# Decayed keys for the delta-rule state update built during the gram stage, kept in a shared base buffer, with the fill schedule retuned

A Trainium2 kernel in Tile, reviewed for correctness before it was run.

## The reference

~~~python
import math
import jax, jax.numpy as jnp
from jax import lax
import numpy as np
D_MODEL = 1024
BATCH = 1
SEQ = 512
DEPTH = 1
CHUNK = 64
QBLOCK = 128
PLE_DIM = 256
N_BRANCH = 4
GDN_HEADS = 4
GDN_HEAD_DIM = 128
GDN_WIDTH = GDN_HEADS * GDN_HEAD_DIM
GDN_CONV = 4
CONV_WIDTH = D_MODEL // 2
CONV_K = 31
SB_HEADS = 8
SB_HEAD_DIM = 64
SB_WIDTH = SB_HEADS * SB_HEAD_DIM
FOX_HEADS = 8
FOX_HEAD_DIM = 64
FOX_WIDTH = FOX_HEADS * FOX_HEAD_DIM
BRANCH_WIDTH = 512
ALPHA = (2 * DEPTH) ** 0.25
BETA = (8 * DEPTH) ** -0.25
EPS = 1e-5
SIZES = ([GDN_WIDTH] * 4 + [GDN_HEADS, GDN_HEADS]
         + [2 * CONV_WIDTH, CONV_WIDTH]
         + [SB_WIDTH] * 4
         + [FOX_WIDTH] * 4 + [FOX_HEADS]
         + [N_BRANCH * D_MODEL])
PROJ_WIDTH = sum(SIZES)
SPLIT_POINTS = [sum(SIZES[:i + 1]) for i in range(len(SIZES) - 1)]
kernel_name = "hybrid_gdn_conformer_stickbreak_fox_encoder"
def layer_norm(x, g, b):
    xf = x.astype(jnp.float32)
    mu = jnp.mean(xf, axis=-1, keepdims=True)
    var = jnp.mean(jnp.square(xf - mu), axis=-1, keepdims=True)
    return ((xf - mu) * lax.rsqrt(var + EPS) * g.astype(jnp.float32) + b.astype(jnp.float32)).astype(x.dtype)
def rms_norm(x, g):
    xf = x.astype(jnp.float32)
    return xf * lax.rsqrt(jnp.mean(jnp.square(xf), axis=-1, keepdims=True) + EPS) * g.astype(jnp.float32)
def l2_normalize(x):
    xf = x.astype(jnp.float32)
    return xf * lax.rsqrt(jnp.sum(jnp.square(xf), axis=-1, keepdims=True) + 1e-6)
def causal_dwconv(x, w):
    k_width, c = w.shape
    xp = jnp.pad(x, ((0, 0), (k_width - 1, 0), (0, 0)))
    return lax.conv_general_dilated(xp, w[:, None, :].astype(x.dtype), window_strides=(1,), padding='VALID',
                                    dimension_numbers=('NWC', 'WIO', 'NWC'), feature_group_count=c)
def gated_delta_rule(q, k, v, g, beta):
    B, T, H, dk = q.shape
    dv = v.shape[-1]
    n = T // CHUNK
    f32 = jnp.float32
    def chunks(a):
        a = a.astype(f32).reshape((B, n, CHUNK, H) + a.shape[3:])
        return jnp.moveaxis(a, 3, 1)
    qc = chunks(q) * dk ** -0.5
    kc, vc, bc = chunks(k), chunks(v), chunks(beta)
    gc = jnp.cumsum(chunks(g), axis=-1)
    idx = jnp.arange(CHUNK)
    incl = idx[:, None] >= idx[None, :]
    strict = idx[:, None] > idx[None, :]
    decay = jnp.where(incl, jnp.exp(jnp.where(incl, gc[..., :, None] - gc[..., None, :], 0.0)), 0.0)
    kb = kc * bc[..., None]
    lower = jnp.where(strict, jnp.einsum('bhncd,bhnsd->bhncs', kb, kc) * decay, 0.0)
    eye = jnp.eye(CHUNK, dtype=f32)
    rhs = jnp.concatenate([vc * bc[..., None], kb * jnp.exp(gc)[..., None]], axis=-1)
    sol = lax.linalg.triangular_solve(eye + lower, rhs, left_side=True, lower=True, unit_diagonal=True)
    u, w = sol[..., :dv], sol[..., dv:]
    a_qk = jnp.einsum('bhncd,bhnsd->bhncs', qc, kc) * decay
    q_dec = qc * jnp.exp(gc)[..., None]
    k_dec = kc * jnp.exp(gc[..., -1:] - gc)[..., None]
    g_last = jnp.exp(gc[..., -1])
    def step(S, xs):
        a_i, q_i, u_i, w_i, k_i, gl = xs
        v_new = u_i - jnp.einsum('bhck,bhkv->bhcv', w_i, S)
        o = jnp.einsum('bhck,bhkv->bhcv', q_i, S) + jnp.einsum('bhcs,bhsv->bhcv', a_i, v_new)
        S = S * gl[..., None, None] + jnp.einsum('bhck,bhcv->bhkv', k_i, v_new)
        return S, o
    xs = tuple(jnp.moveaxis(a, 2, 0) for a in (a_qk, q_dec, u, w, k_dec, g_last))
    _, o = lax.scan(step, jnp.zeros((B, H, dk, dv), f32), xs)
    return o.transpose(1, 0, 3, 2, 4).reshape(B, T, H, dv)
def stick_breaking_attention(q, k, v):
    B, T, H, d = q.shape
    nb = T // QBLOCK
    scale = d ** -0.5
    kh = k.transpose(0, 2, 1, 3)
    vh = v.transpose(0, 2, 1, 3)
    qb = q.reshape(B, nb, QBLOCK, H, d).transpose(1, 0, 3, 2, 4)
    kpos = jnp.arange(T)
    def block(args):
        qi, i = args
        qpos = i * QBLOCK + jnp.arange(QBLOCK)
        mask = kpos[None, :] < qpos[:, None]
        z = jnp.einsum('bhqd,bhsd->bhqs', qi, kh).astype(jnp.float32) * scale
        log_beta = jax.nn.log_sigmoid(z)
        log_rest = jnp.where(mask, jax.nn.log_sigmoid(-z), 0.0)
        between = lax.cumsum(log_rest, axis=3, reverse=True) - log_rest
        att = jnp.where(mask, jnp.exp(log_beta + between), 0.0)
        return jnp.einsum('bhqs,bhsd->bhqd', att, vh.astype(jnp.float32)).astype(q.dtype)
    o = lax.map(block, (qb, jnp.arange(nb)))
    return o.transpose(1, 0, 3, 2, 4).reshape(B, T, H, d)
def forgetting_attention(q, k, v, log_f):
    B, T, H, d = q.shape
    nb = T // QBLOCK
    scale = d ** -0.5
    F = jnp.cumsum(log_f.astype(jnp.float32), axis=1).transpose(0, 2, 1)
    kh = k.transpose(0, 2, 1, 3)
    vh = v.transpose(0, 2, 1, 3)
    qb = q.reshape(B, nb, QBLOCK, H, d).transpose(1, 0, 3, 2, 4)
    Fq = F.reshape(B, H, nb, QBLOCK).transpose(2, 0, 1, 3)
    kpos = jnp.arange(T)
    def block(args):
        qi, fi, i = args
        qpos = i * QBLOCK + jnp.arange(QBLOCK)
        z = jnp.einsum('bhqd,bhsd->bhqs', qi, kh).astype(jnp.float32) * scale
        z = z + fi[..., :, None] - F[:, :, None, :]
        z = jnp.where(kpos[None, :] <= qpos[:, None], z, -jnp.inf)
        att = jax.nn.softmax(z, axis=-1)
        return jnp.einsum('bhqs,bhsd->bhqd', att, vh.astype(jnp.float32)).astype(q.dtype)
    o = lax.map(block, (qb, Fq, jnp.arange(nb)))
    return o.transpose(1, 0, 3, 2, 4).reshape(B, T, H, d)
def hybrid_layer(x, p_i, w_in, b_gate, conv_qkv, a_log, dt_bias, gdn_norm, conv_dw, conv_dw_bias,
                 conv_ln_g, conv_ln_b, forget_bias, w_branch, w_out, w_ple, w_ple_gate, b_ple_gate,
                 ln_g, ln_b):
    B, T, _ = x.shape
    dt = x.dtype
    proj = x @ w_in
    (qA, kA, vA, zA, aA, bA, glu, zB, qC, kC, vC, zC,
     qD, kD, vD, zD, fD, gates) = jnp.split(proj, SPLIT_POINTS, axis=-1)
    qkvA = jax.nn.silu(causal_dwconv(jnp.concatenate([qA, kA, vA], axis=-1), conv_qkv))
    qA, kA, vA = jnp.split(qkvA, 3, axis=-1)
    qA = l2_normalize(qA.reshape(B, T, GDN_HEADS, GDN_HEAD_DIM))
    kA = l2_normalize(kA.reshape(B, T, GDN_HEADS, GDN_HEAD_DIM))
    vA = vA.reshape(B, T, GDN_HEADS, GDN_HEAD_DIM)
    gA = -jnp.exp(a_log.astype(jnp.float32)) * jax.nn.softplus(aA.astype(jnp.float32) + dt_bias.astype(jnp.float32))
    betaA = jax.nn.sigmoid(bA.astype(jnp.float32))
    oA = gated_delta_rule(qA, kA, vA, gA, betaA)
    yA = rms_norm(oA, gdn_norm).reshape(B, T, GDN_WIDTH).astype(dt) * jax.nn.silu(zA)
    g_lin, g_gate = jnp.split(glu, 2, axis=-1)
    hB = g_lin * jax.nn.sigmoid(g_gate)
    hB = causal_dwconv(hB, conv_dw) + conv_dw_bias
    hB = jax.nn.silu(layer_norm(hB, conv_ln_g, conv_ln_b))
    yB = hB * jax.nn.silu(zB)
    oC = stick_breaking_attention(qC.reshape(B, T, SB_HEADS, SB_HEAD_DIM),
                                  kC.reshape(B, T, SB_HEADS, SB_HEAD_DIM),
                                  vC.reshape(B, T, SB_HEADS, SB_HEAD_DIM))
    yC = oC.reshape(B, T, SB_WIDTH) * jax.nn.silu(zC)
    log_f = jax.nn.log_sigmoid(fD.astype(jnp.float32) + forget_bias.astype(jnp.float32))
    oD = forgetting_attention(qD.reshape(B, T, FOX_HEADS, FOX_HEAD_DIM),
                              kD.reshape(B, T, FOX_HEADS, FOX_HEAD_DIM),
                              vD.reshape(B, T, FOX_HEADS, FOX_HEAD_DIM), log_f)
    yD = oD.reshape(B, T, FOX_WIDTH) * jax.nn.silu(zD)
    gate = jax.nn.sigmoid(gates + b_gate).reshape(B, T, N_BRANCH, D_MODEL)
    merged = gate[:, :, 0] * (yA @ w_branch[0])
    merged = merged + gate[:, :, 1] * (yB @ w_branch[1])
    merged = merged + gate[:, :, 2] * (yC @ w_branch[2])
    merged = merged + gate[:, :, 3] * (yD @ w_branch[3])
    mix = merged @ w_out
    r = ALPHA * x + mix
    r = r + jax.nn.sigmoid(r @ w_ple_gate + b_ple_gate) * (p_i @ w_ple)
    return layer_norm(r, ln_g, ln_b)
def setup_inputs(seed: int = 0) -> dict:
    key = jax.random.key(seed)
    ks = jax.random.split(key, 24)
    f32 = jnp.float32
    def nrm(k, shape, s):
        return jax.random.normal(k, shape, f32) * s
    dt_init = jnp.exp(jax.random.uniform(ks[6], (DEPTH, GDN_HEADS), f32, math.log(1e-3), math.log(1e-1)))
    return {
        "x": nrm(ks[0], (BATCH, SEQ, D_MODEL), 1.0),
        "p": nrm(ks[1], (DEPTH, BATCH, SEQ, PLE_DIM), 1.0),
        "w_in": nrm(ks[2], (DEPTH, D_MODEL, PROJ_WIDTH), D_MODEL ** -0.5),
        "b_gate": nrm(ks[3], (DEPTH, N_BRANCH * D_MODEL), 0.02),
        "conv_qkv": nrm(ks[4], (DEPTH, GDN_CONV, 3 * GDN_WIDTH), GDN_CONV ** -0.5),
        "a_log": jnp.log(jax.random.uniform(ks[5], (DEPTH, GDN_HEADS), f32, 1.0, 16.0)),
        "dt_bias": dt_init + jnp.log(-jnp.expm1(-dt_init)),
        "gdn_norm": 1.0 + nrm(ks[7], (DEPTH, GDN_HEAD_DIM), 0.02),
        "conv_dw": nrm(ks[8], (DEPTH, CONV_K, CONV_WIDTH), CONV_K ** -0.5),
        "conv_dw_bias": nrm(ks[9], (DEPTH, CONV_WIDTH), 0.02),
        "conv_ln_g": 1.0 + nrm(ks[10], (DEPTH, CONV_WIDTH), 0.02),
        "conv_ln_b": nrm(ks[11], (DEPTH, CONV_WIDTH), 0.02),
        "forget_bias": 2.0 + nrm(ks[12], (DEPTH, FOX_HEADS), 0.5),
        "w_branch": nrm(ks[13], (DEPTH, N_BRANCH, BRANCH_WIDTH, D_MODEL), BETA * BRANCH_WIDTH ** -0.5),
        "w_out": nrm(ks[14], (DEPTH, D_MODEL, D_MODEL), BETA * D_MODEL ** -0.5),
        "w_ple": nrm(ks[15], (DEPTH, PLE_DIM, D_MODEL), PLE_DIM ** -0.5),
        "w_ple_gate": nrm(ks[16], (DEPTH, D_MODEL, D_MODEL), D_MODEL ** -0.5),
        "b_ple_gate": nrm(ks[17], (DEPTH, D_MODEL), 0.02),
        "ln_g": 1.0 + nrm(ks[18], (DEPTH, D_MODEL), 0.02),
        "ln_b": nrm(ks[19], (DEPTH, D_MODEL), 0.02),
    }
def reference(x, p, w_in, b_gate, conv_qkv, a_log, dt_bias, gdn_norm, conv_dw, conv_dw_bias,
              conv_ln_g, conv_ln_b, forget_bias, w_branch, w_out, w_ple, w_ple_gate, b_ple_gate,
              ln_g, ln_b):
    for i in range(DEPTH):
        x = hybrid_layer(x, p[i], w_in[i], b_gate[i], conv_qkv[i], a_log[i], dt_bias[i], gdn_norm[i],
                         conv_dw[i], conv_dw_bias[i], conv_ln_g[i], conv_ln_b[i], forget_bias[i],
                         w_branch[i], w_out[i], w_ple[i], w_ple_gate[i], b_ple_gate[i], ln_g[i], ln_b[i])
    return x
_first_inputs = setup_inputs
def setup_inputs(seed=0):
    import zlib
    import numpy as np
    out = dict(_first_inputs(seed))
    spreads = {}
    factors = {'b_gate': 8.0,
     'a_log': 8.0,
     'gdn_norm': 60.783,
     'conv_dw_bias': 8.0,
     'conv_ln_g': 52.93,
     'conv_ln_b': 52.524,
     'forget_bias': 58.968,
     'b_ple_gate': 23.627,
     'ln_g': 8.487,
     'ln_b': 8.276}
    for name, (base, spread) in spreads.items():
        noise = np.random.default_rng([zlib.crc32(name.encode()), seed]).standard_normal(out[name].shape)
        drawn = base * np.exp(spread * noise) if base else spread * noise
        out[name] = __import__('jax').numpy.asarray(drawn.astype(out[name].dtype))
    for name, factor in factors.items():
        out[name] = (out[name] * factor).astype(out[name].dtype)
    return out
_narrow_inputs = setup_inputs
def setup_inputs(seed=0):
    out = dict(_narrow_inputs(seed))
    wider = {'gdn_norm': 4.62,
     'conv_ln_g': 4.41,
     'conv_ln_b': 4.34,
     'b_ple_gate': 7.55,
     'ln_g': 3.27,
     'ln_b': 3.28}
    for name, times in wider.items():
        mean = out[name].mean()
        out[name] = (mean + times * (out[name] - mean)).astype(out[name].dtype)
    return out
_drawn_inputs = setup_inputs
def setup_inputs(seed=0):
    import zlib
    import numpy as np
    out = dict(_drawn_inputs(seed))
    spreads = {}
    factors = {}
    for name, (base, spread) in spreads.items():
        noise = np.random.default_rng([zlib.crc32(name.encode()), seed]).standard_normal(out[name].shape)
        drawn = base * np.exp(spread * noise) if base else spread * noise
        out[name] = __import__('jax').numpy.asarray(drawn.astype(out[name].dtype))
    for name, factor in factors.items():
        out[name] = (out[name] * factor).astype(out[name].dtype)
    return out
~~~

## The kernel before

This version passed the check below.

Parts that the change does not touch are left out, as marked.

~~~python
from contextlib import ExitStack
import numpy as np
import concourse.bass as bass
import concourse.tile as tile
from concourse import mybir
from concourse._compat import with_exitstack
F32 = mybir.dt.float32
F32R = mybir.dt.float32r
AF = mybir.ActivationFunctionType
ALU = mybir.AluOpType
AX = mybir.AxisListType
PSUM = bass.MemoryType.PSUM
T, D = 512, 1024
KT = D // 128
ALPHA = 2.0 ** 0.25
EPS = 1e-5
NEG = -1.0e30
BIG = 3.0e38
F1, F2, FB, FL = (4, 6), (2, 2), 14, (24, 24)
FE = (10, 2, 8, 34, 2)
RATE = 0.5
O_QA, O_KA, O_VA, O_ZA, O_AA, O_BA = 0, 512, 1024, 1536, 2048, 2052
O_LIN, O_GLU, O_ZB = 2056, 2568, 3080
O_QC, O_KC, O_VC, O_ZC = 3592, 4104, 4616, 5128
O_QD, O_KD, O_VD, O_ZD, O_FD, O_G = 5640, 6152, 6664, 7176, 7688, 7696
def _units():
    r = lambda o, n=256: list(range(o, o + n))
    u = {}
    for c in range(2):
        for n, o in (("kA", O_KA), ("qA", O_QA), ("vA", O_VA), ("zA", O_ZA), ("zB", O_ZB), ("zC", O_ZC), ("zD", O_ZD),
                     ("vC", O_VC), ("vD", O_VD)):
            u[n, c] = r(o + 256 * c)
    for c in range(4):
        u["glu", c] = r(O_LIN + 128 * c, 128) + r(O_GLU + 128 * c, 128)
        u["qkC", c] = r(O_QC + 128 * c, 128) + r(O_KC + 128 * c, 128)
        u["qkD", c] = r(O_QD + 128 * c, 128) + r(O_KD + 128 * c, 128)
# ... lines 37 to 39 left out
UNITS = _units()
SMALL = list(range(O_FD, O_FD + 8)) + list(range(O_AA, O_AA + 4)) + list(range(O_BA, O_BA + 4))
UIDX = {n: i for i, n in enumerate(UNITS)}
_i = np.arange(128)
IDENT = np.eye(128, dtype=np.float32)
TRI = (_i[:, None] <= _i[None, :]).astype(np.float32)
SLOW = (_i[:, None] > _i[None, :]).astype(np.float32)
MT = []
for _s in (1, 2, 4, 8, 16, 32, 64):
    _same = (_i[:, None] // (2 * _s)) == (_i[None, :] // (2 * _s))
    MT.append((_same & ((_i[:, None] // _s) % 2 == 0) & ((_i[None, :] // _s) % 2 == 1)).astype(np.float32))
LAST = np.concatenate([np.zeros((128, 383)), _i[None, :] == _i[:, None], np.zeros((128, 1))], axis=1).astype(np.float32)
MD = np.where(_i[None, :] <= _i[:, None], 0.0, -NEG).astype(np.float32)
CONSTS = np.concatenate([IDENT, TRI, SLOW, MT[0].T] + MT[1:] + [LAST, MD], axis=1)
@with_exitstack
def trunk(ctx, tc, xT, pT, wi, ws, wb, wo, wg, wp, cst, colp, ln, out):
    nc = tc.nc
    mm = nc.tensor.matmul
    def pool(stack, name, bufs=1, space=None):
        kw = {"space": space} if space else {"reuse_waits": "tile"}
        return stack.enter_context(tc.tile_pool(name=name, bufs=bufs, **kw))
    base = pool(ctx, "base")
    wpool = pool(ctx, "wpool")
    dram = ctx.enter_context(tc.tile_pool(name="dram", bufs=1, space=bass.MemoryType.DRAM))
# ... lines 64 to 69 left out
    def bank(shape=(128, 512)):
        return psW.tile(list(shape), F32, tag="w", name=nm("w"))
    def acc():
        return psP.tile([128, 512], F32, tag="p", name=nm("p"))
    def split(src, n=1024, to=None, eng=nc.vector):
        raw = wpool.tile([128, n], F32, tag="raw", name=nm("raw"), bufs=3)
        nc.sync.dma_start(raw, src)
        hi, lo = to or (wpool.tile([128, n], F32R, tag=t, name=nm(t), bufs=4) for t in ("hi", "lo"))
        nc.scalar.activation(hi, raw, AF.Copy)
        eng.tensor_tensor(lo, raw, hi.bitcast(F32), ALU.subtract)
        return hi, lo
    shared = [False]
    def unit(name, c):
        return [split(wi[UIDX[name, c], j], eng=nc.gpsimd if j and shared[0] else nc.vector) for j in range(2)]
    def mm3(ps, wt, at, first, last):
        (wh, wl), (ah, al) = wt, at
# ... lines 86 to 102 left out
    def parts(hi, lo, f, eng=nc.vector):
        nc.scalar.activation(hi, f, AF.Copy)
        eng.tensor_tensor(lo, f, hi.bitcast(F32), ALU.subtract)
    def unit7(srcs, pl):
        raws = []
        w = {}
        def load():
            for src in srcs:
                raws.append(wpool.tile([128, 1024], F32, tag="raw", name=nm("raw"), bufs=3))
                nc.sync.dma_start(raws[-1], src)
            w["a"] = [r.rearrange("p (k c) -> p k c", k=4)[:, :, 128 * i:128 * i + 128] for r in raws for i in range(2)]
            for t in ("sa", "sb"):
                w[t] = pl.tile([128, 1024], F32, tag=t, name=nm(t))
            q = lambda t, i: t[:, 512 * i:512 * i + 512].rearrange("p (k c) -> p k c", k=4)
            w["s"] = [q(w[t], i) for t in ("sa", "sb") for i in range(2)]
        def sums(second, eng=nc.vector):
            a11, a21, a12, a22 = w["a"]
            s1, s2, s3, s4 = w["s"]
            if second:
                eng.tensor_tensor(s3, a11, a21, ALU.subtract)
                eng.tensor_tensor(s4, a12, s2, ALU.subtract)
            else:
                eng.tensor_tensor(s1, a21, a22, ALU.add)
                eng.tensor_tensor(s2, s1, a11, ALU.subtract)
        def two(n):
            hi, lo = (wpool.tile([128, 1024], F32R, tag=t, name=nm(t), bufs=4) for t in ("hi", "lo"))
            parts(hi, lo, raws[1] if n == "raw" else w[n])
            w["p" + n] = hi, lo
        def one():
            hi, lo = (pl.tile([128, 4, 128], F32R, tag=t + "s", name=nm(t), bufs=2) for t in ("hi", "lo"))
# ... lines 133 to 140 left out
    def proj7(ws7, b, t, pl, then, between):
        b11, b21, b22 = (lambda k: b(k, 0, 256)), (lambda k: b(4 + k, 0, 256)), (lambda k: b(4 + k, 256, 512))
        new = lambda n, w=256: pl.tile([128, w], F32, tag=n, name=nm(n))
        add = lambda o, x, y: nc.vector.tensor_tensor(o, x, y, ALU.add)
        got = []
        def prod(i, src, ps=None):
            ps = ps or acc()
            got.append(ps[:, 0:256])
            if not callable(src):
                src = lambda k, h=src: [p_[:, k, :] for p_ in h]
# ... lines 151 to 154 left out
        p1, c1, c2 = new("p1"), new("c1", 512), new("c2", 512)
        nc.scalar.activation(p1, got[0], AF.Copy)
        between(0)
        yield from prod(1, t[0], bank())
# ... lines 159 to 178 left out
        between(6)
    todo = []
    taps, due = [], [0.0]
    def fill(n):
        while n > 0 and todo:
            try:
                next(todo[0])
                n -= 1
                if taps:
# ... lines 188 to 191 left out
            except StopIteration:
                todo.pop(0)
    def finish(gen):
        while gen in todo:
            fill(1)
    def chain(gen):
        for n in gen:
            fill(n)
    def b4(col):
        return col.unsqueeze(2).to_broadcast([128, 4, 128])
    def h4(m):
        return m.unsqueeze(1).to_broadcast([128, 4, 128])
    def f2(t):
        return t.rearrange("p h t -> p (h t)")
    def b3(ps):
        return ps.rearrange("p (h t) -> p h t", h=4)
    def transpose4(ps, src, idn):
        for h in range(4):
            nc.tensor.transpose(ps[:, 128 * h:128 * h + 128], src(h), idn)
    ident = base.tile([128, 128], F32, tag="ident", name="ident")
    cp = base.tile(list(colp.shape), F32, tag="cp", name="cp")
    ones = base.tile([128, 128], F32, tag="ones", name="ones")
    nc.gpsimd.memset(ones, 1.0)
    mhalf = base.tile([128, 4], F32, tag="mhalf", name="mhalf")
    nc.gpsimd.memset(mhalf, -0.5)
    xhi = base.tile([128, KT, T], F32R, tag="xhi", name="xhi")
    xlo = base.tile([128, KT, T], F32R, tag="xlo", name="xlo")
    dF = dram.tile([8, T], F32, tag="dF", name="dF")
    oB = base.tile([128, 4, T], F32, tag="oB", name="oB")
    hB = base.tile([128, 4, T], F32, tag="hB", name="hB")
# ... lines 222 to 233 left out
    cs = g.tile([128, 1152], F32, tag="cs", name="cs")
    tri, slow = cs[:, 0:128], cs[:, 128:256]
    mt = [cs[:, 256 + 128 * i:384 + 128 * i] for i in range(7)]
    slowr = g.tile([128, 128], F32R, tag="slowr", name="slowr")
    smw = g.tile([128, KT, 48], F32R, tag="smw", name="smw")
    sx = ExitStack()
    xp = pool(sx, "xp")
    smr = xp.tile([128, KT, 16], F32, tag="smr", name="smr")
    k0 = []
    for k, n in ((0, 1), (1, 1), (2, 2), (4, 2), (6, 2)):
        sl = slice(k, k + n)
        xr = xp.tile([128, n, T], F32, tag="xr%d" % n, name=nm("xr"), bufs=4 - n)
        nc.sync.dma_start(xr, xT[:, sl, :])
        wr = xp.tile([128, 256 * n], F32, tag="wr%d" % n, name=nm("wr"), bufs=4 - n)
        nc.sync.dma_start(wr, wi[UIDX["kA", 0], k // 4][:, 256 * (k % 4):256 * (k % 4 + n)])
        if k == 0:
            nc.scalar.dma_start(smr, ws)
        nc.scalar.activation(xhi[:, sl, :], xr, AF.Copy)
        hl = [xp.tile([128, 256 * n], F32R, tag="%s%d" % (t, n), name=nm(t), bufs=5 - n) for t in ("wh", "wl")]
        nc.scalar.activation(hl[0], wr, AF.Copy)
        nc.vector.tensor_tensor(xlo[:, sl, :], xr, xhi[:, sl, :].bitcast(F32), ALU.subtract)
        nc.vector.tensor_tensor(hl[1], wr, hl[0].bitcast(F32), ALU.subtract)
# ... lines 256 to 269 left out
    nc.sync.dma_start(cp, colp)
    nc.sync.dma_start(ident, cst[:, 0:128])
    nc.sync.dma_start(cs, cst[:, 128:1280])
    nc.vector.tensor_copy(slowr, slow)
    sx.close()
    g2 = pool(s1, "g2")
    def gt(tag, bufs=1):
        return g2.tile([128, 4, 128], F32, tag=tag, name=nm(tag), bufs=bufs)
    kqv = {n: g.tile([128, 4, T], F32, tag=n, name=n) for n in ("kA", "qA", "vA")}
    kT, qT, vT = kqv["kA"], kqv["qA"], kqv["vA"]
    def conv4_of(ps, name, off, h, later=None, first=False):
        w = cw4[:, off + h, :]
        a = g2.tile([128, T], F32, tag="cacc", name=nm("cacc"), bufs=2)
        nc.scalar.activation(a, ps, AF.Copy, scale=w[:, 3:4])
        for s in (1, 2, 3):
            nc.vector.scalar_tensor_tensor(a[:, s:], ps[:, :T - s], w[:, 3 - s:4 - s], a[:, s:], ALU.mult, ALU.add)
        def silu(order=False):
            sg = g2.tile([128, T], F32, tag="csg", name=nm("csg"), bufs=2)
            i = nc.scalar.activation(sg, a, AF.Sigmoid)
            if order:
                tc.keep_in_program_order(i)
            nc.gpsimd.tensor_tensor(kqv[name][:, h, :], a, sg, ALU.mult)
        if later is None:
            silu(first)
        else:
            later.append(silu)
    def conv4(name, off, c, later=None):
        pcs = unit(name, c)
        for j in range(2):
            yield from proj(pcs, j, lambda ps: conv4_of(ps, name, off, 2 * c + j, later))
    def zgate(name, dst, tmp):
        def then(ps, c):
            sg = tmp()
            nc.scalar.activation(sg, ps, AF.Sigmoid)
            nc.vector.tensor_tensor(dst[:, c, :], ps, sg, ALU.mult)
        for c2 in range(2):
            pcs = unit(name, c2)
            for j in range(2):
                yield from proj(pcs, j, lambda ps: then(ps, 2 * c2 + j))
    def conv31(c):
        h, a = hB[:, c, :], oB[:, c, :]
        def tap(s):
            if s == 0:
                i = nc.vector.tensor_scalar(a, h, cw31[:, c, 30:31], cb[:, c:c + 1], ALU.mult, ALU.add)
            else:
                i = nc.vector.scalar_tensor_tensor(a[:, s:], h[:, :T - s], cw31[:, c, 30 - s:31 - s], a[:, s:], ALU.mult, ALU.add)
            tc.keep_in_program_order(i)
        return [lambda s=s: tap(s) for s in range(31)]
    csg = lambda: g2.tile([128, T], F32, tag="csg", name=nm("csg"), bufs=2)
    def glu(c):
        pcs = unit("glu", c)
        pl = []
        yield from proj(pcs, 0, pl.append)
        def then(pg):
            sg = csg()
            nc.scalar.activation(sg, pg, AF.Sigmoid)
            nc.vector.tensor_tensor(hB[:, c, :], pl[0], sg, ALU.mult)
            taps.extend(conv31(c))
        yield from proj(pcs, 1, then)
    for h in range(2):
        conv4_of(pk0[h], "kA", 4, h, first=True)
    zA = base.tile([128, 4, T], F32, tag="zA", name="zA")
    zC = base.tile([128, 4, T], F32, tag="zC", name="zC")
    k1s = []
    k1 = conv4("kA", 4, 1, k1s)
    vq = [conv4(n, o, c) for n, o in (("vA", 8), ("qA", 0)) for c in range(2)]
    zAw = zgate("zA", zA, csg)
    todo += [k1] + vq + [zAw] + [glu(c) for c in range(4)] + [zgate("zC", zC, csg)]
    srow = g.tile([16, T], F32, tag="srow", name="srow")
    nc.vector.tensor_copy(srow, sp[0:16, :])
    nc.vector.tensor_tensor(srow, sp[32:48, :], srow, ALU.add)
    scp = bank()
    for i in range(4):
        nc.tensor.transpose(scp[:, 16 * i:16 * i + 16], srow[:, 128 * i:128 * i + 128], ident[0:16, 0:16])
    sc = g.tile([128, 4, 16], F32, tag="sc", name="sc")
    nc.vector.tensor_copy(sc, scp[:, 0:64].rearrange("p (i c) -> p i c", c=16))
    def log1pexp(y, tiles):
        ay, e, u, l = tiles
        nc.vector.scalar_tensor_tensor(ay, y, -1.0, y, ALU.mult, ALU.max)
        tc.keep_in_program_order(nc.scalar.activation(e, ay, AF.Exp, scale=-1.0))
        nc.vector.tensor_scalar(u, e, 1.0, None, ALU.add)
        nc.scalar.activation(l, u, AF.Ln)
        nc.vector.tensor_scalar(u, u, -1.0, None, ALU.add)
        nc.vector.tensor_tensor(u, e, u, ALU.subtract)
        nc.scalar.activation(ay, l, AF.Exp, scale=-1.0)
        nc.vector.tensor_tensor(u, u, ay, ALU.mult)
        nc.vector.tensor_tensor(l, l, u, ALU.add)
        return l
    be = g.tile([128, 4, 4], F32, tag="be", name="be")
    tc.keep_in_program_order(nc.scalar.preload_act_table_set("natural_log_exp_and_others"))
    tc.keep_in_program_order(nc.scalar.activation(be, sc[:, :, 12:16], AF.Exp, scale=-1.0))
    nc.vector.tensor_scalar(be, be, 1.0, None, ALU.add)
    nc.vector.reciprocal(be, be)
    ya = g.tile([128, 4, 4], F32, tag="ya", name="ya")
    nc.vector.tensor_tensor(ya, sc[:, :, 8:12], dtb.unsqueeze(1).to_broadcast([128, 4, 4]), ALU.add)
    la = log1pexp(ya, [g.tile([128, 4, 4], F32, tag="l1p%d" % i, name=nm("l1p")) for i in range(4)])
    nc.vector.scalar_tensor_tensor(ya, ya, 0.0, la, ALU.max, ALU.add)
    ea = g.tile([128, 4], F32, tag="ea", name="ea")
    tc.keep_in_program_order(nc.scalar.activation(ea, alog, AF.Exp))
    g16 = g.tile([128, 4, 4], F32, tag="g16", name="g16")
    nc.vector.scalar_tensor_tensor(g16, ya, -1.0, ea.unsqueeze(1).to_broadcast([128, 4, 4]), ALU.mult, ALU.mult)
    row = lambda t, n: f2(gt(t, n))[0:8, :]
    y = row("L", 4)
    nc.vector.tensor_scalar(y, srow[0:8, :], fb, None, ALU.add)
# ... lines 374 to 377 left out
    nc.sync.dma_start(dF, fc)
    fill(FE[0])
    cum = bank()
    g16f = g16.rearrange("p a b -> p (a b)")
# ... lines 382 to 384 left out
    ex = g.tile([128, 48], F32, tag="ex", name="ex")
    nc.scalar.activation(ex, cum[:, 0:48], AF.Exp)
    EG = [ex[:, 4 * c:4 * c + 4] for c in range(4)]
    ER = [ex[:, 16 + 4 * c:20 + 4 * c] for c in range(4)]
    GL = [ex[:, 32 + 4 * c:36 + 4 * c] for c in range(4)]
    gh = g.tile([128, 4, 4], F32R, tag="gh", name="gh")
    gl_ = g.tile([128, 4, 4], F32R, tag="gl", name="gl")
    nc.vector.tensor_copy(gh, g16)
    nc.vector.tensor_tensor(gl_, g16, gh.bitcast(F32), ALU.subtract)
    W = []
    for c in range(4):
        dp = bank()
        for n_, (eng, part) in enumerate(((nc.gpsimd, gh), (nc.vector, gl_))):
            gm = g2.tile([128, 4, 128], F32R, tag="gm", name=nm("gm"), bufs=2)
            eng.tensor_tensor(gm, h4(tri), b4(part[:, c, :].bitcast(F32)), ALU.mult)
            mm(dp, lhsT=slowr, rhs=f2(gm), start=n_ == 0, stop=n_ == 1)
        e = gt(f"W{c}")
        tc.keep_in_program_order(nc.scalar.activation(f2(e), dp, AF.Exp))
        W.append(e)
        fill(FE[1])
    finish(k1)
    for f in k1s:
        f(True)
    dL = [dram.tile([4, 129, 128], F32, tag=f"dL{c}", name=f"dL{c}") for c in range(4)]
    dX = [dram.tile([4, 129, 128], F32, tag=f"dX{c}", name=f"dX{c}") for c in range(4)]
    dU = [dram.tile([4, 129, 128], F32, tag=f"dU{c}", name=f"dU{c}") for c in range(4)]
    zt = gt("Q", 2)
    nc.gpsimd.memset(f2(zt), 0.0)
    Ls, cols = [], []
    Lb = g2.tile([128, 16, 16], F32, tag="Lb", name="Lb")
# ... lines 415 to 419 left out
    def gram(c):
        ts = slice(128 * c, 128 * c + 128)
        nc.sync.dma_start(rows(dX[c]), zt)
        nc.sync.dma_start(rows(dU[c]), zt)
        kp = bank()
        transpose4(kp, lambda h: kT[:, h, ts], ident)
        col = g.tile([128, 32], F32, tag=f"col{c}", name=nm("col"))
        cols.append(col)
        rk, brk, nkb, kds = (col[:, 4 * i:4 * i + 4] for i in range(4))
        for h in range(4):
            junk = g2.tile([128, 128], F32, tag="junk", name=nm("junk"), bufs=2)
            nc.scalar.activation(junk, kp[:, 128 * h:128 * h + 128], AF.Square, accum_out=col[:, 28 + h:29 + h])
        nc.vector.tensor_scalar(col[:, 28:32], col[:, 28:32], 1e-6, None, ALU.add)
        nc.gpsimd.tensor_tensor(rk, col[:, 28:32], mhalf, ALU.pow)
        nc.vector.tensor_tensor(brk, rk, be[:, c, :], ALU.mult)
        nc.vector.scalar_tensor_tensor(nkb, brk, -1.0, EG[c], ALU.mult, ALU.mult)
        nc.vector.tensor_tensor(kds, rk, ER[c], ALU.mult)
        for h in range(4):
            nc.vector.scalar_tensor_tensor(W[c][:, h, :], W[c][:, h, :], rk[:, h:h + 1], tri, ALU.mult, ALU.mult)
        kkp = bank()
        for h in range(4):
            mm(kkp[:, 128 * h:128 * h + 128], lhsT=kT[:, h, ts], rhs=kT[:, h, ts], start=True, stop=True)
        kDs[c] = gt("kkD", 2)
        nc.vector.tensor_tensor(kDs[c], b3(kkp), W[c], ALU.mult)
    def lower(c):
        lp = bank()
        transpose4(lp, lambda h: kDs[c][:, h, :], ident)
        L = gt("L", 4)
        nc.vector.tensor_tensor(L, b3(lp), b4(cols[c][:, 4:8]), ALU.mult)
        Ls.append(L)
        nc.sync.dma_start(rows(dL[c]), L)
        nc.sync.dma_start(Lb[32 * c:32 * c + 32], blocks(dL[c]))
    for c in range(5):
        if c < 4:
            gram(c)
        if c:
            lower(c - 1)
        fill(FE[2])
    Xb = g2.tile([128, 16, 16], F32, tag="Xb", name="Xb")
    pr_ = g2.tile([128, 256], F32, tag="prod", name="prod")
# ... lines 460 to 466 left out
    Ub = g2.tile([128, 16, 16], F32, tag="Ub", name="Ub")
    nc.vector.tensor_copy(Ub, Xb.rearrange("p i j -> p j i"))
    for c in range(4):
        nc.sync.dma_start(blocks(dU[c]), Ub[32 * c:32 * c + 32])
        nc.sync.dma_start(blocks(dX[c]), Xb[32 * c:32 * c + 32])
    fill(FE[3])
    Us = {}
    def double(cs_):
        X, Q = {}, {}
        for c in cs_:
            Us[c], X[c] = gt(f"U{c}"), gt("X", 2)
            nc.sync.dma_start(Us[c], rows(dU[c]))
            nc.sync.dma_start(X[c], rows(dX[c]))
        for i in range(4, 7):
            if i > 4:
                for c in cs_:
                    tp = bank()
                    transpose4(tp, lambda h: X[c][:, h, :], ident)
                    nc.scalar.activation(f2(Us[c]), tp, AF.Copy)
                yield FE[4]
            for c in cs_:
                qq = bank()
                for h in range(4):
                    mm(qq[:, 128 * h:128 * h + 128], lhsT=Ls[c][:, h, :], rhs=Us[c][:, h, :], start=True, stop=True)
                Q[c] = gt("Q", 2)
                nc.vector.tensor_tensor(Q[c], b3(qq), h4(mt[i]), ALU.mult)
            yield 1
            for c in cs_:
                xp_ = bank()
                for h in range(4):
                    l, r = (Q[c], X[c]) if i < 6 else (X[c], Q[c])
                    mm(xp_[:, 128 * h:128 * h + 128], lhsT=l[:, h, :], rhs=r[:, h, :], start=True, stop=True)
                y = X[c] if i < 6 else Us[c]
                nc.vector.tensor_tensor(y, y, b3(xp_), ALU.subtract)
            yield 1
    chain(double((0, 1)))
    chain(double((2, 3)))
    finish(vq[3])
    S = None
    os_ = {}
    def norm_out(c):
        ts = slice(128 * c, 128 * c + 128)
        rq, sq, qs2, ro = (cols[c][:, 4 * i:4 * i + 4] for i in range(4, 8))
        o, so = os_[c]
        op = bank()
        transpose4(op, lambda h: o[:, h, :], ident)
        nc.vector.scalar_tensor_tensor(zA[:, :, ts], b3(op), gnorm, zA[:, :, ts], ALU.mult, ALU.mult)
    for c in range(4):
        ts = slice(128 * c, 128 * c + 128)
        col = cols[c]
        rk, brk, nkb, kds, rq, sq, qs2, ro = (col[:, 4 * i:4 * i + 4] for i in range(8))
        U = Us[c]
        if c:
            ksp = bank()
            for h in range(4):
                mm(ksp[:, 128 * h:128 * h + 128], lhsT=kT[:, h, ts], rhs=S[:, h, :], start=True, stop=True)
        vp = bank()
        transpose4(vp, lambda h: vT[:, h, ts], ident)
        r = gt("L", 4)
        nc.vector.tensor_tensor(r, b3(vp), b4(be[:, c, :]), ALU.mult)
        if c:
            for h in range(4):
                nc.vector.scalar_tensor_tensor(r[:, h, :], ksp[:, 128 * h:128 * h + 128], nkb[:, h:h + 1], r[:, h, :], ALU.mult, ALU.add)
        if c < 3:
            kp = bank()
            transpose4(kp, lambda h: kT[:, h, ts], ident)
            kdec = gt("Q", 2)
            nc.vector.tensor_tensor(kdec, b3(kp), b4(kds), ALU.mult)
        qkp = bank()
        for h in range(4):
            mm(qkp[:, 128 * h:128 * h + 128], lhsT=kT[:, h, ts], rhs=qT[:, h, ts], start=True, stop=True)
        At = gt("kkD", 2)
        nc.vector.tensor_tensor(At, b3(qkp), W[c], ALU.mult)
        fill(2)
        vps = bank()
        for h in range(4):
            mm(vps[:, 128 * h:128 * h + 128], lhsT=U[:, h, :], rhs=r[:, h, :], start=True, stop=True)
        V = gt("X", 2)
        nc.scalar.activation(f2(V), vps, AF.Copy)
        qp = bank()
        transpose4(qp, lambda h: qT[:, h, ts], ident)
        for h in range(4):
            junk = g2.tile([128, 128], F32, tag="junk", name=nm("junk"), bufs=2)
# ... lines 550 to 555 left out
        if c < 3:
            sps = bank()
            for h in range(4):
                mm(sps[:, 128 * h:128 * h + 128], lhsT=kdec[:, h, :], rhs=V[:, h, :], start=True, stop=True)
            Sn = gt("S", 2)
            if c == 0:
                nc.vector.tensor_copy(f2(Sn), sps)
            else:
                for h in range(4):
                    nc.vector.scalar_tensor_tensor(Sn[:, h, :], S[:, h, :], GL[c][:, h:h + 1], sps[:, 128 * h:128 * h + 128], ALU.mult, ALU.add)
        o = gt("o", 2)
        p2 = bank()
        for h in range(4):
            mm(p2[:, 128 * h:128 * h + 128], lhsT=At[:, h, :], rhs=V[:, h, :], start=True, stop=True)
        nc.scalar.activation(f2(o), p2, AF.Copy)
        if c:
            p1 = bank()
            for h in range(4):
                mm(p1[:, 128 * h:128 * h + 128], lhsT=qT[:, h, ts], rhs=S[:, h, :], start=True, stop=True)
            for h in range(4):
                nc.vector.scalar_tensor_tensor(o[:, h, :], p1[:, 128 * h:128 * h + 128], EG[c][:, h:h + 1], o[:, h, :], ALU.mult, ALU.add)
        if c < 3:
            S = Sn
        so = g.tile([128, 4], F32, tag=f"so{c}", name=nm("so"))
        for h in range(4):
            junk = g2.tile([128, 128], F32, tag="junk", name=nm("junk"), bufs=2)
            nc.scalar.activation(junk, o[:, h, :], AF.Square, accum_out=so[:, h:h + 1])
        nc.vector.tensor_tensor(so, so, qs2, ALU.mult)
        nc.vector.tensor_scalar(so, so, 1.0 / 128, EPS, ALU.mult, ALU.add)
        nc.gpsimd.tensor_tensor(ro, so, mhalf, ALU.pow)
        nc.vector.tensor_tensor(ro, ro, rq, ALU.mult)
        nc.gpsimd.tensor_tensor(o, o, b4(ro), ALU.mult)
        os_[c] = o, so
        fill(3)
        if c:
            if c == 1:
                finish(zAw)
            norm_out(c - 1)
    fill(8)
    norm_out(3)
    fill(9999)
    s1.close()
    fin = pool(ctx, "fin")
    merged = fin.tile([128, KT, T], F32, tag="merged", name="merged")
    tmp = lambda: fin.tile([128, T], F32, tag="t", name=nm("t"), bufs=2)
    def ysplit(y, half):
        yh = fin.tile([128, 4, T], F32R, tag="yh", name=nm("yh"))
        yl = fin.tile([128, 4, T], F32R, tag="yl", name=nm("yl"))
        f = 0.5 if half else 1.0
        for c in range(4):
            nc.scalar.activation(yh[:, c, :], y[:, c, :], AF.Copy, scale=f)
            nc.vector.scalar_tensor_tensor(yl[:, c, :], y[:, c, :], f, yh[:, c, :].bitcast(F32), ALU.mult, ALU.subtract)
        return yh, yl
    def gates(b, c4, ysf, half, nth):
        yh, yl = ysf()
        pcs = unit("g%d" % b, c4)
        wbp = split(wb[b, c4])
        for j in range(2):
            d = 2 * c4 + j
            sg = fin.tile([128, T], F32, tag="sg", name=nm("sg"), bufs=2)
            bias = (bgh if half else bg)[:, 8 * b + d:8 * b + d + 1]
            if half:
                then = lambda pg: nc.scalar.activation(sg, pg, AF.Tanh, bias=bias, scale=0.5)
            else:
                then = lambda pg: nc.scalar.activation(sg, pg, AF.Sigmoid, bias=bias)
            yield from proj(pcs, j, then)
            pb = bank()
            for k in range(4):
                mm3(pb, wsl([wbp], k, 128 * j, 128 * j + 128), (yh[:, k, :], yl[:, k, :]), k == 0, k == 3)
                yield
            dst = merged[:, d, :] if nth == 0 else sg
            if half:
                nc.vector.scalar_tensor_tensor(dst, sg, 1.0, pb, ALU.add, ALU.mult)
            else:
                nc.vector.tensor_tensor(dst, pb, sg, ALU.mult)
            if nth:
                nc.gpsimd.tensor_tensor(merged[:, d, :], merged[:, d, :], sg, ALU.add)
    s2 = ExitStack()
    at = pool(s2, "at")
    masks = at.tile([128, 640], F32, tag="masks", name="masks")
    last, far = masks[:, 0:512], masks[:, 512:640]
    nc.sync.dma_start(masks, cst[:, 1280:1920])
    bgh = fin.tile([128, 32], F32, tag="bgh", name="bgh")
    nc.vector.tensor_scalar(bgh, bg, 0.5, None, ALU.mult)
    BANKS = [[(3, 0)], [(0, 0), (2, 128)], [(1, 0)]]
    TBANKS = [[(0, 0)], [(1, 0), (3, 384)], [(2, 0)]]
    def values(name, v):
        for c in range(2):
            pcs = unit(name, c)
            for i2 in range(2):
                ps = acc()
                for ii in range(2):
                    i = 2 * i2 + ii
                    for k in range(KT):
                        mm3(ps[:, 256 * ii:256 * ii + 256], xs(k, 128 * i, 128 * i + 128), wsl(pcs, k, 0, 256), k == 0, k == KT - 1)
                        if k % 2:
                            yield
                nc.scalar.activation(v[:, 2 * i2:2 * i2 + 2, 256 * c:256 * c + 256], ps.rearrange("p (i c) -> p i c", i=2), AF.Copy)
    qk, bias = {}, {}
    def heads(name, pr):
        pcs = unit(name, pr)
        fox = name == "qkD"
        qs = -0.125 if fox else 0.125
        t = [at.tile([128, T], F32R, tag=n, name=nm(n), bufs=2) for n in ("qh", "ql", "kh", "kl")]
        def qthen(ps):
            nc.scalar.activation(t[0], ps, AF.Copy, scale=qs)
            nc.vector.scalar_tensor_tensor(t[1], ps, qs, t[0].bitcast(F32), ALU.mult, ALU.subtract)
        def kthen(ps):
            nc.scalar.activation(t[2], ps, AF.Copy)
            nc.vector.tensor_tensor(t[3], ps, t[2].bitcast(F32), ALU.subtract)
        yield from proj(pcs, 0, qthen)
        yield from proj(pcs, 1, kthen)
        qk[name, pr] = t
        if fox:
            both = base.tile([128, 4, T], F32, tag="oB" if pr % 2 else "hB", name=nm("F"))
            plain, diag = both[:, 0:2, :], both[:, 2:4, :]
            nc.sync.dma_start(plain, bass.AP(dF.tensor, dF.offset + 2 * pr * T, [[0, 128], [T, 2], [1, T]]))
            for hh in range(2):
                nc.gpsimd.tensor_tensor(b3(diag[:, hh, :]), b3(plain[:, hh, :]), h4(far), ALU.add)
            bias[pr] = plain, diag
    def pair(name, pr, v, dst, f1, f2_):
# ... lines 677 to 679 left out
        for segs in BANKS:
            pss = [bank(), bank()]
            for i, o in segs:
                n = 128 * (i + 1)
                tq = slice(128 * i, 128 * i + 128)
                for lq, lk in ((qh, kh), (qh, kl), (ql, kh)):
                    for hh in range(2):
                        ro = slice(64 * hh, 64 * hh + 64)
                        mm(pss[hh][:, o:o + n], lhsT=lq[ro, tq], rhs=lk[ro, 0:n], start=lq is qh and lk is kh, stop=lq is ql)
            w = max(o + 128 * (i + 1) for i, o in segs)
            for hh in range(2):
                ps = pss[hh]
                a = at.tile([128, T], F32, tag="a", name=nm("a"), bufs=6)
                if not fox:
                    rs = at.tile([128, T], F32, tag="rs", name=nm("rs"), bufs=2)
                    nc.scalar.activation(rs[:, 0:w], ps[:, 0:w], AF.Sigmoid, scale=-1.0)
                    nc.scalar.activation(a[:, 0:w], ps[:, 0:w], AF.Sigmoid)
                for i, o in segs:
                    n = 128 * (i + 1)
                    d = o + n - 128
                    if fox:
                        st = at.tile([128, 4], F32, tag="st", name=nm("st"), bufs=6)
                        fp, fd = bias[pr]
                        if i:
                            nc.vector.tensor_tensor_reduce(a[:, o:d], ps[:, o:d], fp[:, hh, 0:n - 128], 1.0, BIG, ALU.add, ALU.min, st[:, 0:1])
                        nc.vector.tensor_tensor_reduce(a[:, d:o + n], ps[:, d:o + n], fd[:, hh, n - 128:n], 1.0, st[:, 0:1] if i else BIG,
                                                       ALU.add, ALU.min, st[:, 1:2])
                        nc.scalar.activation(a[:, o:o + n], a[:, o:o + n], AF.Exp, bias=st[:, 1:2], scale=-1.0, accum_out=st[:, 2:3])
                        nc.vector.reciprocal(st[:, 3:4], st[:, 2:3])
                        nc.vector.tensor_scalar(a[:, o:o + n], a[:, o:o + n], st[:, 3:4], None, ALU.mult)
                    else:
                        rv = rs[:, o + 1:o + n][:, ::-1]
                        nc.vector.tensor_tensor_scan(rv, rv, last[:, 512 - n:511][:, ::-1], 0.0, ALU.mult, ALU.add)
# ... lines 713 to 717 left out
        for n_, segs in enumerate(TBANKS):
            for hh in range(2):
                ps = bank()
                for j, o in segs:
                    for i in range(j, 4):
                        nc.tensor.transpose(ps[:, o + 128 * (i - j):o + 128 * (i - j) + 128], att[hh, i][:, 128 * j:128 * j + 128], ident)
                w = max(o + 128 * (4 - j) for j, o in segs)
                t = at.tile([128, T], F32, tag="aT", name=nm("aT"), bufs=6)
                if hh and fox:
                    nc.vector.tensor_copy(t[:, 0:w], ps[:, 0:w])
                else:
                    nc.scalar.activation(t[:, 0:w], ps[:, 0:w], AF.Copy)
                for j, o in segs:
                    aT[hh, j] = t[:, o:o + 128 * (4 - j)]
# ... lines 732 to 734 left out
        for j in range(4):
            for hh in range(2):
                c0 = 128 * pr + 64 * hh
                mm(po[64 * hh:64 * hh + 64, 128 * j:T], lhsT=v[:, j, c0:c0 + 64], rhs=aT[hh, j], start=j == 0, stop=j == 3)
        nc.vector.tensor_tensor(dst[:, pr, :], po, dst[:, pr, :], ALU.mult)
    def attention(name, v, dst, others, first=lambda: None):
        hs = [heads(name, pr) for pr in range(4)]
        todo.append(hs[0])
        for pr in range(4):
            finish(hs[pr])
            if pr == 0:
                first()
            if pr < 3:
                todo.append(hs[pr + 1])
            todo.append(others(pr))
            chain(pair(name, pr, v, dst, F1, F2))
            if pr < 3:
                fill(FB)
    def once(f):
        got = []
        return lambda: got[0] if got else got.append(f()) or got[0]
    shared[0] = True
    v = at.tile([128, 4, 512], F32, tag="v", name=nm("v"))
    todo.append(values("vC", v))
    ysA = once(lambda: ysplit(zA, False))
    fill(9999)
    attention("qkC", v, zC, lambda pr: gates(0, pr, ysA, False, 0))
    while taps:
        taps.pop(0)()
    shared[0] = False
    zD = base.tile([128, 4, T], F32, tag="zA", name="zD")
    v = at.tile([128, 4, 512], F32, tag="v", name=nm("v"))
    todo += [zgate("zD", zD, tmp), values("vD", v)]
    fill(FL[0])
    xn = []
    for i in range(4):
        ps = bank()
        transpose4(ps, lambda c: oB[:, c, 128 * i:128 * i + 128], ident)
        st = fin.tile([128, 12], F32, tag="lst", name=nm("lst"), bufs=2)
# ... lines 774 to 778 left out
        a = at.tile([128, T], F32, tag="a", name=nm("a"), bufs=6)
# ... lines 780 to 806 left out
    def gates7(b, c4, ysf, nth, tx, w7, wbp, nxt, nxtb):
        yh, yl = ysf()
        sgs = []
        def then(j, c):
            sg = fin.tile([128, T], F32, tag="sg", name=nm("sg"), bufs=2)
# ... lines 812 to 845 left out
    xf = mp.tile([128, KT, T], F32, tag="mh", name="xf")
# ... lines 847 to 850 left out
    for t in ("hB", "oB", "zC"):
        t = base.tile([128, 2, 4, 256], F32R, tag=t, name=nm("T"))
# ... lines 853 to 871 left out
    for n, (b, c4) in enumerate(us):
        if (b, c4) == (3, 0):
            ys = ysplit(zD, False)
            mh = mp.tile([128, KT, T], F32R, tag="mh", name="mh")
            ml = mp.tile([128, KT, T], F32R, tag="ml", name="ml")
# ... lines 877 to 882 left out
    r = fin.tile([128, KT, T], F32, tag="merged", name="r")
    rh = base.tile([128, KT, T], F32R, tag="xhi", name="rh")
    rl = base.tile([128, KT, T], F32R, tag="xlo", name="rl")
    pp = fin.tile([128, 4, T], F32R, tag="yh", name="pp")
    for k in range(2):
        t = fin.tile([128, T], F32, tag="t", name=nm("t"), bufs=2)
# ... lines 889 to 891 left out
    for c4 in range(4):
        pcs = [split(wo[c4, j]) for j in range(2)]
        for j in range(2):
            d = 2 * c4 + j
            xr = fin.tile([128, T], F32, tag="t", name=nm("t"), bufs=2)
# ... lines 897 to 903 left out
    lnt = base.tile([128, 4, T], F32, tag="oB", name="lnt")
    lnr = lnt.rearrange("p a b -> p (a b)")
    bpt = base.tile([128, 4, T], F32, tag="hB", name="bpt")
# ... lines 907 to 909 left out
    rt = mp.tile([128, 4, 1024], F32, tag="mh", name="rt")
    st = fin.tile([128, 4, 3, 6], F32, tag="bst", name="bst")
# ... lines 912 to 917 left out
    def after(hf, i, a, b, pg, pb, eng):
        n, c0 = b - a, 512 * hf + a
        sg = fin.tile([128, T], F32, tag="sg", name=nm("sg"), bufs=2)
# ... lines 921 to 924 left out
    wpt = mp.tile([128, 4, 1024], F32R, tag="ml", name="wpt")
# ... lines 926 to 951 left out
    for i in range(4):
# ... lines 953 to 960 left out
        mv = fin.tile([128, 2], F32, tag="mv", name=nm("mv"), bufs=2)
        rs = fin.tile([128, 1], F32, tag="rs", name=nm("rs"), bufs=2)
# ... lines 963 to 1001 left out
def kernel(**inputs):
# ... lines 1003 to 1006 left out
    args = [nc.dram_tensor(n, a.shape, mybir.dt.from_np(a.dtype), kind="ExternalInput").ap() for n, a in arrays.items()]
    args.append(nc.dram_tensor("out", (T, D), F32, kind="ExternalOutput").ap())
# ... lines 1009 to 1013 left out
~~~

## The change

The gram stage already transposes each key chunk into PSUM to get row norms. The change scales that same transpose by `kds` on the scalar engine and keeps it in `kd`, so the serial state scan no longer repeats four transposes and a vector multiply per chunk. `kd` borrows the base slot of tag `zC`, and the real `zC` tile is made only when its gate projection starts. The interleaving counts `FE` are raised so that more projection work runs in the earlier stages.

~~~diff
--- before.py
+++ after.py
@@ -16,9 +16,9 @@
 EPS = 1e-5
 NEG = -1.0e30
 BIG = 3.0e38
 F1, F2, FB, FL = (4, 6), (2, 2), 14, (24, 24)
-FE = (10, 2, 8, 34, 2)
+FE = (10, 4, 10, 40, 2)
 RATE = 0.5
 O_QA, O_KA, O_VA, O_ZA, O_AA, O_BA = 0, 512, 1024, 1536, 2048, 2052
 O_LIN, O_GLU, O_ZB = 2056, 2568, 3080
 O_QC, O_KC, O_VC, O_ZC = 3592, 4104, 4616, 5128
@@ -301,8 +301,9 @@
         def then(ps, c):
             sg = tmp()
             nc.scalar.activation(sg, ps, AF.Sigmoid)
             nc.vector.tensor_tensor(dst[:, c, :], ps, sg, ALU.mult)
+        dst = dst() if callable(dst) else dst
         for c2 in range(2):
             pcs = unit(name, c2)
             for j in range(2):
                 yield from proj(pcs, j, lambda ps: then(ps, 2 * c2 + j))
@@ -328,14 +329,18 @@
         yield from proj(pcs, 1, then)
     for h in range(2):
         conv4_of(pk0[h], "kA", 4, h, first=True)
     zA = base.tile([128, 4, T], F32, tag="zA", name="zA")
-    zC = base.tile([128, 4, T], F32, tag="zC", name="zC")
+    kd = base.tile([128, 4, T], F32, tag="zC", name="kd")
     k1s = []
     k1 = conv4("kA", 4, 1, k1s)
     vq = [conv4(n, o, c) for n, o in (("vA", 8), ("qA", 0)) for c in range(2)]
     zAw = zgate("zA", zA, csg)
-    todo += [k1] + vq + [zAw] + [glu(c) for c in range(4)] + [zgate("zC", zC, csg)]
+    zCs = []
+    def newzC():
+        zCs.append(base.tile([128, 4, T], F32, tag="zC", name="zC"))
+        return zCs[0]
+    todo += [k1] + vq + [zAw] + [glu(c) for c in range(4)] + [zgate("zC", newzC, csg)]
     srow = g.tile([16, T], F32, tag="srow", name="srow")
     nc.vector.tensor_copy(srow, sp[0:16, :])
     nc.vector.tensor_tensor(srow, sp[32:48, :], srow, ALU.add)
     scp = bank()
@@ -435,8 +440,12 @@
         nc.vector.scalar_tensor_tensor(nkb, brk, -1.0, EG[c], ALU.mult, ALU.mult)
         nc.vector.tensor_tensor(kds, rk, ER[c], ALU.mult)
         for h in range(4):
             nc.vector.scalar_tensor_tensor(W[c][:, h, :], W[c][:, h, :], rk[:, h:h + 1], tri, ALU.mult, ALU.mult)
+        if c < 3:
+            for h in range(4):
+                hs = slice(128 * h, 128 * h + 128)
+                nc.scalar.activation(kd[:, c, hs], kp[:, hs], AF.Copy, scale=kds[:, h:h + 1])
         kkp = bank()
         for h in range(4):
             mm(kkp[:, 128 * h:128 * h + 128], lhsT=kT[:, h, ts], rhs=kT[:, h, ts], start=True, stop=True)
         kDs[c] = gt("kkD", 2)
@@ -526,13 +535,9 @@
         nc.vector.tensor_tensor(r, b3(vp), b4(be[:, c, :]), ALU.mult)
         if c:
             for h in range(4):
                 nc.vector.scalar_tensor_tensor(r[:, h, :], ksp[:, 128 * h:128 * h + 128], nkb[:, h:h + 1], r[:, h, :], ALU.mult, ALU.add)
-        if c < 3:
-            kp = bank()
-            transpose4(kp, lambda h: kT[:, h, ts], ident)
-            kdec = gt("Q", 2)
-            nc.vector.tensor_tensor(kdec, b3(kp), b4(kds), ALU.mult)
+        kdec = b3(kd[:, c, :])
         qkp = bank()
         for h in range(4):
             mm(qkp[:, 128 * h:128 * h + 128], lhsT=kT[:, h, ts], rhs=qT[:, h, ts], start=True, stop=True)
         At = gt("kkD", 2)
@@ -594,8 +599,9 @@
     fill(8)
     norm_out(3)
     fill(9999)
     s1.close()
+    zC = zCs[0]
     fin = pool(ctx, "fin")
     merged = fin.tile([128, KT, T], F32, tag="merged", name="merged")
     tmp = lambda: fin.tile([128, T], F32, tag="t", name=nm("t"), bufs=2)
     def ysplit(y, half):
~~~

## The check

The check is the build for the chip, then a run in the instruction-level simulator with its race detector on. The run must end, and the outputs must be finite and agree with the reference within bounds. The ways it can end:

A. it passes
B. a data race: two accesses to the same memory (SBUF, PSUM or DRAM) that nothing orders, a PSUM bank conflict among them
C. a semaphore race: a wait that different increments can meet, or an increment or clear that is not ordered with a wait and can change what the wait sees
D. deadlock or hang: instructions wait on each other for ever, whether the build finds the cycle, the simulator stops, or the run times out
E. NaN or inf turns up in an output or on the way
F. wrong values: finite, but they differ from the reference by more than the check allows
G. a read of memory that was never written or still holds another tile's data, or an access out of bounds
H. the build refuses the kernel: no space, an operand or instruction that the hardware rules do not allow, or a check of the builder such as low-precision accumulation
I. the chip stops the program with an error

## The review, before the run

**`kd` contents.** `nc.scalar.activation(kd[:, c, hs], kp[:, hs], AF.Copy, scale=kds[:, h:h + 1])` gives the same product per head as the old `b3(kp)` times `b4(kds)`. The Trainium skill's "ScalarE: Activation LUTs" page allows a per-partition scale operand, and `conv4_of` already uses one with `AF.Copy`. Chunks 0..2 are written. For c = 3, `b3(kd[:, c, :])` only builds a view, and the read is under `if c < 3`. Safe.

**`kp` bank in `gram`.** It is now held through the squares, the pow and `kds`. Nothing in that path waits on later work, so it costs time only.

**Slot of tag `zC`.** The queue is `[k1] + vq + [zAw] + glu + zC`. The body of `proj` is not shown. `KT` is 8, and `gates` yields once per `mm3`, so eight yields per projection is assumed. The gate for `zC` then starts after 16 + 64 + 32 + 64 = 176 steps.

Fills before the scan are 10 + 16 + 50 + 40 + 20 = 136. Up to the last `kd` read at c = 2 there are 18 more, which makes 154. So `zC` is first written after every `kd` access in code, and its slot wait can be met. `zCs[0]` exists after `fill(9999)`. The later F32R tile of that tag has the same byte size.

**`dst() if callable(dst)`.** `zA` and `zD` are tiles, which are not expected to be callable. The rebound name is the one that `then` closes over. Safe.

**The retuned counts.** This is the least trusted place. `k1` defers its silu: `later.append(silu)`. Its two `cacc` tiles (`bufs=2`) therefore stay live until `for f in k1s: f(True)`, so no other `conv4_of` may be emitted before that loop.

- Before the change, the steps emitted by then are 10 + 4·2 = 18. `k1` takes 16 and the first `vA` unit gets 2, so its `then` is not reached.
- After the change they are 10 + 4·4 = 26. `k1` takes 16 and the first `vA` projection takes steps 17 to 24. Step 25 calls `conv4_of(ps, "vA", 8, 0)`, ahead of the `k1s` loop. `finish(k1)` does nothing by then.

That call asks for a third `cacc` tile while both slots belong to `k1`. Its `later` is None, so it also emits its silu at once, with a first write to a `csg` tile. The chain is then:

1. The `vA` copy into `a` waits for a `cacc` slot. The slot is freed only once the first `k1` silu has read its `a`, with the Sigmoid and the gpsimd multiply.
2. That `k1` Sigmoid is the first write of its own `csg` tile. In code it comes after the `vA` silu's `csg` tile, and tiles of one tag take their slots in code order.
3. The `vA` Sigmoid reads the `a` that has no slot yet.

The cycle is `cacc` → `k1` silu → `csg` order → `vA` silu → `cacc`. Reordering other ready work does not break it, because both tags are held in order. The `k1` silus also gate `gram(2)` and `gram(3)`, which read `kT` for all heads, so the kernel cannot finish. A slot deadlock of this kind is found at build.

The result depends on the hidden yield count. With y yields per projection, the old version avoided this when 3y + 1 > 18, and the new one meets it when 3y + 1 ≤ 26, so y = 6 to 8 fails. Nine or more yields, or slots granted out of order within a tag, would let it through.

**Numerics, races and bounds.** The values are unchanged. Tile orders every access to `kd`, and no new uninitialised read or illegal operand was found.

Chances: A 22%, B 1%, C 1%, D 69%, E 1%, F 2%, G 2%, H 2%, I 0%.

Forecast: D

## The result

The version deadlocked.

~~~text
DeadlockException: Deadlock detected!
Tile cacc_73_450 (needed by I-451, InstActivation from kernel.py::283) is waiting for a slot of tag 'cacc' of pool 'g2' (bufs=2); all of that tag's slots are held by cacc_46_332, cacc_57_390.
Tile p_108_638 (needed by I-639, InstMatmult from kernel.py::86) is waiting for a slot of tag 'p' of pool 'psP' (bufs=3); all of that tag's slots are held by p_64_407, p_75_458, p_95_560.
Tile hi_144_837 (needed by I-839, InstActivation from kernel.py::78) is waiting for a slot of tag 'hi' of pool 'wpool' (bufs=4); all of that tag's slots are held by hi_122_718, hi_125_724, hi_90_550, hi_93_556.
Tile raw_160_971 (needed by I-972, InstDMACopy from kernel.py::76) is waiting for a slot of tag 'raw' of pool 'wpool' (bufs=3); all of that tag's slots are held by raw_143_835, raw_146_841, raw_157_965.
If the tiles on a line above must be live at the same time, raise bufs= for their tag or give some of them another tag.
  line 1015, in kernel: with tile.TileContext(nc) as tc:
~~~

## The repair

A later version passed the same check. Against the failing version:

~~~diff
--- before.py
+++ after.py
@@ -11,19 +11,19 @@
 AX = mybir.AxisListType
 PSUM = bass.MemoryType.PSUM
 T, D = 512, 1024
 KT = D // 128
 ALPHA = 2.0 ** 0.25
 EPS = 1e-5
 NEG = -1.0e30
 BIG = 3.0e38
 F1, F2, FB, FL = (4, 6), (2, 2), 14, (24, 24)
-FE = (10, 4, 10, 40, 2)
+FE = (10, 2, 10, 40, 2)
 RATE = 0.5
 O_QA, O_KA, O_VA, O_ZA, O_AA, O_BA = 0, 512, 1024, 1536, 2048, 2052
 O_LIN, O_GLU, O_ZB = 2056, 2568, 3080
 O_QC, O_KC, O_VC, O_ZC = 3592, 4104, 4616, 5128
 O_QD, O_KD, O_VD, O_ZD, O_FD, O_G = 5640, 6152, 6664, 7176, 7688, 7696
 def _units():
     r = lambda o, n=256: list(range(o, o + n))
     u = {}
     for c in range(2):
~~~

## Why

**The fault.** The change raised `FE[1]` from 2 to 4. That count feeds `fill(FE[1])`, which runs four times before `for f in k1s: f(True)`.

`k1` is the one generator that passes a `later` list, so `conv4_of` does `later.append(silu)` for it. Its two `cacc` tiles are written when its projections end, but their last readers are emitted only in the `k1s` loop. With `bufs=2`, no other `conv4_of` may be emitted in between.

**The count.** `proj` is left out, so eight yields per projection is inferred. `k1` takes 16 steps.

- Before: 10 + 4·2 = 18 steps. The first `vA` projection has run two of its eight, so its `then` is not reached.
- After: 10 + 4·4 = 26. Steps 17 to 24 run that projection, and step 25 calls `conv4_of` for `vA`. By then `finish(k1)` finds nothing left to do.

**The message.** Counting printed lines from the mark "lines 256 to 269 left out", `kernel.py::283` is `nc.scalar.activation(a, ps, AF.Copy, scale=w[:, 3:4])`, the first write of a `cacc` tile. In code order:

1. `cacc_46_332` and `cacc_57_390` are written. Only `k1`'s tiles have their release deferred, so these are taken to be `k1`'s two.
2. I-451 asks for `cacc_73_450`.
3. The silus that read the two held tiles are emitted.

I-451 therefore waits for a slot that only later code frees. The later code must also wait for I-451. The `vA` silu's `csg` tile precedes the `k1` silus' `csg` tiles in code, tiles of one tag are first written in code order, and the `vA` Sigmoid needs I-451's result.

A second possible link is `tc.keep_in_program_order(i)`, which `f(True)` applies to the `k1` Sigmoids. The message has no `csg` line, so it does not show which link closes the cycle.

The `p`, `hi` and `raw` lines fit a backlog. Accumulators cannot be evacuated, so weights are not consumed and loads stall behind them. Raising `bufs` on those tags would not free `cacc`.

**The repair.** It changes one number, `FE[1]` from 4 back to 2. That gives 18 steps before the `k1s` loop again, so the `k1` silus are emitted before any `vA` `conv4_of`. This removes the bad emission order and does not just silence the check. The rule is still enforced only by the step count, and nothing in the printed code states it.

The repaired version keeps `FE[2]` = 10, `FE[3]` = 40, `kd`, `newzC`, `zC = zCs[0]` and the new `kdec`, and it passes. None of them caused this deadlock; the two raised counts act only after the `k1s` loop.

A structural alternative is to put `k1` alone in `todo` at first and append everything that follows it, in the same order, after the `k1s` loop. Moving `vq` alone to the end would put the `newzC` gate ahead of `finish(vq[3])`, and so ahead of the `kd` reads. Another is to give `cacc` a third slot (2 KiB more per partition; whether it fits is not shown). Neither was run.

**Not settled.** The exact yields per projection are not shown. With y yields, the old pass and the new failure together fit y of 6 to 8.

## On a chip

The build raises the exception, so no program reaches the chip and no harm there is shown. The fault lies in the order in which instructions are emitted against two slots. This rests on the tool message and the code, not on a skill page.

## The review in hindsight

The review was right, and the deciding step was the count "After the change they are 10 + 4·4 = 26", set beside `later.append(silu)` and `bufs=2`. It named the tag that the tool then listed first.

Three details are wrong or incomplete. It says the `k1` silus gate "`gram(2)` and `gram(3)`". In `gram`, `c` is a time chunk, and every trip reads `kT[:, h, ts]` for all four heads, so all four grams depend on them.

Its `csg` link does close a cycle by the rule that tiles of one tag are first written in code order, but it does not mention that `f(True)` puts `tc.keep_in_program_order` on the same Sigmoids, which could close it as well. The message shows neither link.

It foretold only the `cacc` wait and not the backlog on `p`, `hi` and `raw`, which does not alter the forecast.

## What to carry to other kernels

When an interleaving count is raised, add up the steps up to each place where deferred work is emitted, and list which new tiles are asked for before it. A tile whose last reader is deferred keeps its slot until that reader has run, so where that reader must also wait for a later request for the same tag (here through the order of first writes within a tag), the request must find a free slot. In a deadlock report with several tags, look first for the one whose holders are freed only by code after the waiter; here the other lines fit a backlog behind it. One restored count made this kernel pass, with the larger data-flow change left in place.
